# A change to a kernel

A Trainium2 kernel in Tile. Each change is traced through the code before it is run; then its result is given, and at the end why.

## The inputs

From the reference program:

~~~python
D_MODEL = 1024
BATCH = 1
SEQ = 512
DEPTH = 2
HEAD_DIM = 64
ROPE_THETA = 10000.0
NORM_EPS = 1e-6
PLE_DIM = 256
BLOCK = 128
A_HEADS = 8
IDX_HEADS = 8
IDX_DIM = 64
TOPK_MAX = 256
B_HEADS = 8
B_KV_HEADS = 2
B_WINDOW = 128
C_HEADS = 8
C_PATTERNS = ((128, 1), (512, 4), (2048, 16))
D_HEADS = 4
D_QK_DIM = 64
D_V_DIM = 128
A_WIDTH = A_HEADS * HEAD_DIM
B_WIDTH = B_HEADS * HEAD_DIM
C_WIDTH = C_HEADS * HEAD_DIM
D_WIDTH = D_HEADS * D_V_DIM
EVEN_SPLITS = (A_WIDTH, HEAD_DIM, HEAD_DIM, IDX_HEADS * IDX_DIM, IDX_DIM, IDX_HEADS, A_WIDTH,
               B_WIDTH, B_KV_HEADS * HEAD_DIM, B_KV_HEADS * HEAD_DIM, B_WIDTH)
ODD_SPLITS = (C_WIDTH, C_WIDTH, C_WIDTH, C_WIDTH,
              D_HEADS * 2 * D_QK_DIM, D_HEADS * 2 * D_QK_DIM, D_WIDTH, D_WIDTH)
kernel_name = 'hybrid_dsa_swa_dilated_diff_trunk'
~~~

The reference program's inputs, by name, type and shape:

~~~text
x: float32 [1, 512, 1024]
p: float32 [2, 1, 512, 256]
norm_gain: float32 [2, 1024]
w_in_even: float32 [1, 1024, 3016]
w_out_even: float32 [1, 1024, 1024]
a_q_gain: float32 [1, 64]
a_k_gain: float32 [1, 64]
idx_k_gain: float32 [1, 64]
b_q_gain: float32 [1, 64]
b_k_gain: float32 [1, 64]
b_sinks: float32 [1, 8]
w_in_odd: float32 [1, 1024, 4096]
w_out_odd: float32 [1, 1024, 1024]
c_q_gain: float32 [1, 64]
c_k_gain: float32 [1, 64]
d_q_gain: float32 [1, 64]
d_k_gain: float32 [1, 64]
d_lambda_q1: float32 [1, 64]
d_lambda_k1: float32 [1, 64]
d_lambda_q2: float32 [1, 64]
d_lambda_k2: float32 [1, 64]
d_subln_gain: float32 [1, 128]
ple_norm_gain: float32 [2, 1024]
w_ple_gate: float32 [2, 1024, 1024]
w_ple_proj: float32 [2, 256, 1024]
~~~

## The kernel

This version passes the check below.

~~~python
import math
from contextlib import ExitStack
import numpy as np
import concourse.bass as bass
import concourse.tile as tile
from concourse import mybir
from concourse._compat import with_exitstack
F32 = mybir.dt.float32
F32R = mybir.dt.float32r
AF = mybir.ActivationFunctionType
ALU = mybir.AluOpType
AX = mybir.AxisListType
P = 128
T = 512
NT = T // P
D = 1024
NK = D // P
HD = 64
EPS = 1e-6
BIG = 1.0e30
GONE = -3.0e38
BOOST = 0
NA = True
VECS = ("a_q_gain", "a_k_gain", "idx_k_gain", "b_q_gain", "b_k_gain", "c_q_gain", "c_k_gain", "d_q_gain", "d_k_gain",
        "d_lambda_q1", "d_lambda_k1", "d_lambda_q2", "d_lambda_k2")
CPACK = 1792
TOPK = 128
IDX_SCALE = 512.0 ** -0.5
LAMBDA_INIT = 0.8 - 0.6 * math.exp(-0.3)
EVEN = dict(aq=0, ak=512, av=576, iq=640, ik=1152, iw=1216, ag=1224, bq=1736, bk=2248, bv=2376, bg=2504)
ODD = dict(cq=0, ck=512, cv=1024, cg=1536, dq=2048, dk=2560, dv=3072, dg=3584)
@with_exitstack
def tile_trunk(ctx: ExitStack, tc: tile.TileContext, a: dict, out: bass.AP):
    nc = tc.nc
    PSUM = bass.MemoryType.PSUM
    const = ctx.enter_context(tc.tile_pool(name="const", bufs=1))
    sb = ctx.enter_context(tc.tile_pool(name="sb", bufs=2))
    ps = ctx.enter_context(tc.tile_pool(name="ps", bufs=1, space=PSUM))
    cnt = [0]
    def uid(s):
        cnt[0] += 1
        return f"{s}{cnt[0]}"
    def s_bank():
        return ps.tile([P, 512], F32, name=uid("sk"), tag="sk", bufs=2)
    def t_bank():
        return ps.tile([P, 512], F32, name=uid("tk"), tag="tk", bufs=1)
    def mm_bank():
        return ps.tile([P, 512], F32, name=uid("mm"), tag="mm", bufs=4)
    def o_bank():
        return ps.tile([P, 512], F32, name=uid("ob"), tag="ob", bufs=1)
    def slot(shape, dt=F32):
        return sb.tile(shape, dt, name=uid("slot"), tag="slot", bufs=5)
    def tmp(shape=(P, 512), tag="t", bufs=4, dt=F32):
        return sb.tile(list(shape), dt, name=uid(tag), tag=tag, bufs=bufs)
    def tiny(n, tag="tiny", bufs=8):
        return sb.tile([P, n], F32, name=uid(tag), tag=f"{tag}{n}", bufs=bufs)
    X = const.tile([P, NT, D], F32, name="X")
    def load_x(t):
        nc.sync.dma_start(out=X[:, t, :], in_=a["x"][0, t * P:(t + 1) * P, :])
    def gain_tile(src):
        g = sb.tile([P, D], F32, name=uid("gain"), tag="gain", bufs=1)
        nc.sync.dma_start(out=g, in_=src.partition_broadcast(P))
        return g
    cpack = const.tile([P, CPACK], F32, name="cpack")
    ident = const.tile([P, P], F32, name="ident")
    cs = cpack[:, 0:256].rearrange("p (t d) -> p t d", t=NT)
    sn = cpack[:, 256:512].rearrange("p (t d) -> p t d", t=NT)
    mcausal = cpack[:, 512:1024]
    mwin = cpack[:, 1024:1280]
    mdil = cpack[:, 1280:1792]
    vpack = const.tile([P, len(VECS) * HD + 8], F32, name="vpack")
    mhalf = const.tile([P, 8], F32, name="mhalf")
    nc.vector.memset(mhalf, -0.5)
    def vec(name):
        i = VECS.index(name)
        return vpack[:, i * HD:(i + 1) * HD]
    sinkp = vpack[:, len(VECS) * HD:]
    AT = const.tile([P, 2, NK, T], F32R, name="AT")
    Y = const.tile([P, NK, T], F32, name="Y")
    def hilo(hi, lo, src):
        nc.scalar.copy(out=hi, in_=src)
        nc.vector.tensor_tensor(out=lo, in0=src, in1=hi.bitcast(F32), op=ALU.subtract)
    def load_w(parts, kts):
        raws = []
        n = sum(w for _, w in parts)
        for kt in kts:
            raw = sb.tile([P, 512], F32, name=uid("raw"), tag="raw", bufs=4)
            o = 0
            for src, w in parts:
                nc.sync.dma_start(out=raw[:, o:o + w], in_=src[kt * P:(kt + 1) * P, :])
                o += w
            raws.append((kt, raw[:, :n]))
        return raws, n
    def split_w(raws_n):
        raws, n = raws_n
        pieces = []
        for kt, raw in raws:
            w2 = sb.tile([P, 2, 512], F32R, name=uid("w2"), tag="w2", bufs=8)
            hilo(w2[:, 0, :n], w2[:, 1, :n], raw)
            pieces.append((kt, w2))
        return pieces, n
    def weights(parts, kts):
        out_ = []
        for kt in kts:
            with tc.high_priority(offset=BOOST):
                ps_, n = split_w(load_w(parts, [kt]))
            out_ += ps_
        return out_, n
    gated = {}
    PASSES = ((0, 0), (0, 1), (1, 0))
    def proj_tok(pieces_n, evac, tiles=range(NT), order="kt", act=None):
        pieces, n = pieces_n
        act = AT if act is None else act
        banks = {}
        last = len(pieces) - 1
        def mms(t, i):
            kt, w2 = pieces[i]
            for c, (xa, wa) in enumerate(PASSES):
                nc.tensor.matmul(banks[t][:, :n], act[:, xa, kt, t * P:(t + 1) * P], w2[:, wa, :n],
                                 start=(i == 0 and c == 0), stop=(i == last and c == 2))
        if order == "kt":
            for t in tiles:
                banks[t] = mm_bank()
            for i in range(last + 1):
                for t in tiles:
                    mms(t, i)
            for t in tiles:
                evac(t, banks[t])
        else:
            for t in tiles:
                banks[t] = mm_bank()
                for i in range(last + 1):
                    mms(t, i)
                evac(t, banks[t])
    def proj_gate(pieces_n, y0, done):
        pieces, n = pieces_n
        banks = [mm_bank() for _ in range(4)]
        last = len(pieces) - 1
        for i, (kt, w2) in enumerate(pieces):
            for m in range(4):
                for c, (xa, wa) in enumerate(PASSES):
                    nc.tensor.matmul(banks[m], w2[:, wa, m * P:(m + 1) * P], AT[:, xa, kt, :],
                                     start=(i == 0 and c == 0), stop=(i == last and c == 2))
        d = done * P
        for m in range(4):
            y = Y[:, y0 + m, :]
            th = tmp()
            nc.scalar.activation(out=th, in_=banks[m], func=AF.Tanh, scale=0.5)
            if done:
                nc.vector.scalar_tensor_tensor(out=th[:, :d], in0=th[:, :d], scalar=1.0, in1=banks[m][:, :d],
                                               op0=ALU.add, op1=ALU.mult)
            if done < NT:
                nc.vector.scalar_tensor_tensor(out=y[:, d:], in0=th[:, d:], scalar=1.0, in1=banks[m][:, d:],
                                               op0=ALU.add, op1=ALU.mult)
            if done:
                nc.vector.tensor_tensor(out=y[:, :d], in0=y[:, :d], in1=th[:, :d], op=ALU.mult)
        gated[y0] = True
    def rs_pow(ss, n, eps):
        e = tiny(n)
        nc.gpsimd.tensor_scalar(out=e, in0=ss, scalar1=1.0, scalar2=eps, op0=ALU.mult, op1=ALU.add)
        rs = tiny(n)
        nc.gpsimd.tensor_tensor(out=rs, in0=e, in1=mhalf[:, :n], op=ALU.pow)
        return rs
    def norm_tile(t, g):
        h = sb.tile([P, D], F32, name=uid("h"), tag="h", bufs=1)
        ss = tiny(1)
        nc.scalar.activation(out=h, in_=X[:, t, :], func=AF.Square, scale=1.0 / 32.0, accum_out=ss)
        rs = rs_pow(ss, 1, EPS)
        for half in range(2):
            c = slice(half * 512, half * 512 + 512)
            nc.vector.scalar_tensor_tensor(out=h[:, c], in0=X[:, t, c], scalar=rs[:, 0:1], in1=g[:, c],
                                           op0=ALU.mult, op1=ALU.mult)
            b = s_bank()
            for i in range(4):
                kt = half * 4 + i
                nc.tensor.transpose(b[:, i * P:(i + 1) * P], h[:, kt * P:(kt + 1) * P], ident)
            hs = slice(half * 4, half * 4 + 4)
            bv = b.rearrange("p (k n) -> p k n", k=4)
            hilo(AT[:, 0, hs, t * P:(t + 1) * P], AT[:, 1, hs, t * P:(t + 1) * P], bv)
    def rope_gain(name, qscale):
        tab = sb.tile([P, 2, NT, HD], F32, name=uid("tab"), tag="tab", bufs=3)
        rope_table(tab[:, 0], tab[:, 1], name, qscale)
        return tab
    def rope_table(tabc, tabs, name, qscale):
        g = vec(name)
        nc.vector.scalar_tensor_tensor(out=tabc, in0=cs, scalar=qscale,
                                       in1=g.unsqueeze(1).to_broadcast([P, NT, HD]), op0=ALU.mult, op1=ALU.mult)
        for half in range(2):
            lo, other = half * 32, 32 - half * 32
            nc.vector.scalar_tensor_tensor(out=tabs[:, :, lo:lo + 32], in0=sn[:, :, lo:lo + 32], scalar=qscale,
                                           in1=g[:, other:other + 32].unsqueeze(1).to_broadcast([P, NT, 32]),
                                           op0=ALU.mult, op1=ALU.mult)
    def rope(raw, nh, tabc, tabs, normed):
        if normed:
            sq = tmp()
            nc.scalar.activation(out=sq[:, :nh * HD], in_=raw, func=AF.Square)
            ss = tiny(nh)
            nc.vector.tensor_reduce(out=ss, in_=sq[:, :nh * HD].rearrange("p (h d) -> p h d", h=nh),
                                    axis=AX.X, op=ALU.add)
            rs = rs_pow(ss, nh, HD * EPS)
        else:
            rs = None
        t1 = tmp()
        t2 = tmp()
        nc.vector.tensor_tensor(out=t1[:, :nh * HD].rearrange("p (h d) -> p h d", h=nh),
                                in0=raw.rearrange("p (h d) -> p h d", h=nh), in1=tabc, op=ALU.mult)
        nc.vector.tensor_tensor(out=t2[:, :nh * HD].rearrange("p (h s d) -> p h s d", h=nh, s=2),
                                in0=raw.rearrange("p (h s d) -> p h s d", h=nh, s=2)[:, :, ::-1, :],
                                in1=tabs.rearrange("p h (s d) -> p h s d", s=2), op=ALU.mult)
        nc.vector.tensor_tensor(out=t1[:, :nh * HD], in0=t1[:, :nh * HD], in1=t2[:, :nh * HD], op=ALU.add)
        return t1, rs
    def head_evac(dst, tab, normed=True):
        def evac(t, bank):
            raw = tmp(tag="raww", bufs=2)
            nc.scalar.copy(out=raw, in_=bank)
            bc = [P, 8, HD]
            y, rs = rope(raw, 8, tab[0][:, t, :].unsqueeze(1).to_broadcast(bc),
                         tab[1][:, t, :].unsqueeze(1).to_broadcast(bc), normed)
            if normed:
                nc.vector.tensor_tensor(out=y.rearrange("p (h d) -> p h d", h=8),
                                        in0=y.rearrange("p (h d) -> p h d", h=8),
                                        in1=rs.unsqueeze(2).to_broadcast(bc), op=ALU.mult)
            b = t_bank()
            for i in range(4):
                nc.tensor.transpose(b[:, i * P:(i + 1) * P], y[:, i * P:(i + 1) * P], ident)
            nc.scalar.copy(out=dst[:, :, t * P:(t + 1) * P], in_=b.rearrange("p (k n) -> p k n", k=4))
        return evac
    def exp_rows(bank, o, n, mask, init, nm, den):
        pr = sb.tile([P, 512], F32, name=uid("pr"), tag="pr", bufs=6)
        nc.vector.tensor_tensor_reduce(out=pr[:, :n], in0=bank[:, o:o + n], in1=mask, scale=1.0,
                                       scalar=init, op0=ALU.add, op1=ALU.min, accum_out=nm)
        nc.scalar.activation(out=pr[:, :n], in_=pr[:, :n], func=AF.Exp, scale=-1.0, bias=nm,
                             accum_out=den)
        return pr
    def probs_t(prs, nkb):
        outs = []
        groups = [[0, 1]] if nkb * len(prs) <= 4 and len(prs) == 2 else [[j] for j in range(len(prs))]
        for grp in groups:
            b = t_bank()
            o = 0
            pt = sb.tile([P, 512], F32, name=uid("pt"), tag="pt", bufs=2)
            for j in grp:
                mine = []
                for kb in range(nkb):
                    nc.tensor.transpose(b[:, o:o + P], prs[j][:, kb * P:(kb + 1) * P], ident)
                    mine.append(pt[:, o:o + P])
                    o += P
                outs.append(mine)
            nc.scalar.copy(out=pt[:, :o], in_=b[:, :o])
        return outs
    def scores(qT, kT, p, qb, key0, n, hk):
        outs = []
        for j in range(2):
            bank = s_bank()
            off = 0
            rows = slice(64 * j, 64 * j + 64)
            nc.tensor.matmul(bank[:, off:off + n], qT[rows, p, qb * P:(qb + 1) * P],
                             kT(hk + j)[rows, key0 * P:key0 * P + n], start=True, stop=True)
            outs.append((bank, off))
        return outs
    def attend(qb, key0, qT, kT, V, mask, y0, sink=None, norm_act=False):
        nkb = qb + 1 - key0
        n = nkb * P
        ob = o_bank()
        for p in range(4):
            prs = []
            nm = tiny(2, tag="nm")
            den = tiny(2, tag="den")
            for j, (bank, off) in enumerate(scores(qT, kT, p, qb, key0, n, 2 * p)):
                h = 2 * p + j
                init = 3.0e38 if sink is None else sink[0][:, h:h + 1]
                prs.append(exp_rows(bank, off, n, mask[:, :n], init, nm[:, j:j + 1], den[:, j:j + 1]))
            if sink is not None:
                es = tiny(2, tag="es")
                nc.vector.tensor_tensor(out=es, in0=nm, in1=sink[1][:, 2 * p:2 * p + 2], op=ALU.add)
                nc.scalar.activation(out=es, in_=es, func=AF.Exp)
                nc.vector.tensor_tensor(out=den, in0=den, in1=es, op=ALU.add)
            r = tiny(2, tag="r")
            nc.vector.reciprocal(out=r, in_=den)
            for j in range(2):
                if norm_act:
                    nc.scalar.activation(out=prs[j][:, :n], in_=prs[j][:, :n], func=AF.Copy, scale=r[:, j:j + 1])
                else:
                    nc.vector.tensor_scalar(out=prs[j][:, :n], in0=prs[j][:, :n], scalar1=r[:, j:j + 1],
                                            scalar2=None, op0=ALU.mult)
            pts = probs_t(prs, nkb)
            for kb in range(nkb):
                for j in range(2):
                    nc.tensor.matmul(ob[64 * j:64 * j + 64, p * P:(p + 1) * P], V(2 * p + j, key0 + kb),
                                     pts[j][kb], start=(kb == 0), stop=(kb == nkb - 1))
        put_y(y0, qb, ob, 0.5)
    def put_y(y0, qb, bank, scale):
        ys = Y[:, y0:y0 + 4, qb * P:(qb + 1) * P]
        bv = bank.rearrange("p (k n) -> p k n", k=4)
        if gated.get(y0):
            nc.vector.scalar_tensor_tensor(out=ys, in0=bv, scalar=scale, in1=ys, op0=ALU.mult, op1=ALU.mult)
        else:
            nc.scalar.activation(out=ys, in_=bv, func=AF.Copy, scale=scale)
    def split_y(m):
        hilo(AT[:, 0, m, :], AT[:, 1, m, :], Y[:, m, :])
    def add_x(col):
        def evac(t, bank):
            nc.vector.tensor_tensor(out=X[:, t, col:col + 512], in0=X[:, t, col:col + 512], in1=bank, op=ALU.add)
        return evac
    def ple_pT(layer):
        pT = slot([P, 2, 2, T], F32R)
        for t in range(NT):
            pt_ = tmp()
            nc.sync.dma_start(out=pt_[:, :256], in_=a["p"][layer, 0, t * P:(t + 1) * P, :])
            b = t_bank()
            for i in range(2):
                nc.tensor.transpose(b[:, i * P:(i + 1) * P], pt_[:, i * P:(i + 1) * P], ident)
            bv = b[:, :256].rearrange("p (k n) -> p k n", k=2)
            hilo(pT[:, 0, :, t * P:(t + 1) * P], pT[:, 1, :, t * P:(t + 1) * P], bv)
        return pT
    def ple_half(layer, pT, c):
        pw = slot([P, NT, 512])
        wp = weights([(a["w_ple_proj"][layer][:, c * 512:(c + 1) * 512], 512)], range(2))
        def evac(t, bank):
            nc.scalar.copy(out=pw[:, t, :], in_=bank)
        proj_tok(wp, evac, act=pT)
        return pw
    def cols(w, o, n=512):
        return [(w[:, o:o + n], n)]
    def out_half(wout, y0, order):
        for c in range(2):
            w = weights(cols(wout, c * 512), range(y0, y0 + 4))
            if c == 0:
                for m in range(y0, y0 + 4):
                    split_y(m)
            proj_tok(w, add_x(c * 512), order="kt" if c == 0 else order)
    def ple(layer, pws, last):
        for c in range(2):
            w = weights(cols(a["w_ple_gate"][layer], c * 512), range(NK))
            def evac(t, bank, c=c):
                th = tmp()
                nc.scalar.activation(out=th, in_=bank, func=AF.Tanh, scale=0.5)
                nc.vector.scalar_tensor_tensor(out=th, in0=th, scalar=1.0, in1=pws[c][:, t, :],
                                               op0=ALU.add, op1=ALU.mult)
                xs = X[:, t, c * 512:(c + 1) * 512]
                nc.vector.scalar_tensor_tensor(out=xs, in0=th, scalar=0.5, in1=xs, op0=ALU.mult, op1=ALU.add)
                if last:
                    nc.sync.dma_start(out=out[0, t * P:(t + 1) * P, c * 512:(c + 1) * 512], in_=xs)
            proj_tok(w, evac, order="tok")
    def causal(qb):
        return mcausal[:, (3 - qb) * P:]
    we = a["w_in_even"][0]
    def ecols(k):
        return cols(we, EVEN[k])
    load_x(1)
    nc.sync.dma_start(out=ident, in_=a["c_ident"])
    gain = gain_tile(a["norm_gain"][0])
    wiq = load_w(ecols("iq"), range(4))
    load_x(2)
    norm_tile(1, gain)
    wiq, n = split_w(wiq)
    for kt in range(4, 8):
        wiq += split_w(load_w(ecols("iq"), [kt]))[0]
    wiq = (wiq, n)
    load_x(3)
    nc.sync.dma_start(out=cpack, in_=a["c_pack"])
    load_x(0)
    nc.sync.dma_start(out=vpack, in_=a["c_vecs"].partition_broadcast(P))
    wsm = []
    for i in range(2):
        wr = slot([P, 4, 512])
        nc.sync.dma_start(out=wr[:, :, :456], in_=a["w_small"][i * 512:(i + 1) * 512, :].rearrange("(k p) n -> p k n", p=P))
        wsm.append(wr)
    for t in (2, 3, 0):
        norm_tile(t, gain)
    iqT = slot([P, 4, T])
    proj_tok(wiq, head_evac(iqT, (cs, sn), normed=False), order="tok", tiles=(1, 2, 3))
    wsmall = split_w(([(kt, wsm[kt // 4][:, kt % 4, :456]) for kt in range(NK)], 456))
    ktab = Y[:, 0:4, :].rearrange("p a (b h d) -> p (a b) h d", b=2, h=4).rearrange("p (u t) h d -> p u t h d", u=2)
    for i, (gname, sc) in enumerate((("a_k_gain", 8.0), ("idx_k_gain", 8.0 * IDX_SCALE), ("b_k_gain", 8.0),
                                     ("b_k_gain", 8.0))):
        rope_table(ktab[:, 0, :, i, :], ktab[:, 1, :, i, :], gname, sc)
    kTe = slot([P, 4, T])
    Ve = const.tile([P, NT, 200], F32, name="Ve")
    def small_evac(t, bank):
        raw = tmp(tag="raww", bufs=2)
        nc.scalar.copy(out=raw[:, :256], in_=bank[:, :256])
        nc.scalar.copy(out=Ve[:, t, :], in_=bank[:, 256:456])
        y, rs = rope(raw[:, :256], 4, ktab[:, 0, t], ktab[:, 1, t], True)
        z = tmp()
        nc.vector.tensor_tensor(out=z.rearrange("p (h u d) -> p h u d", h=4, u=2),
                                in0=y[:, :256].rearrange("p (h d) -> p h d", h=4).unsqueeze(2).to_broadcast([P, 4, 2, HD]),
                                in1=rs.unsqueeze(2).unsqueeze(3).to_broadcast([P, 4, 2, HD]), op=ALU.mult)
        b = t_bank()
        for i in range(4):
            nc.tensor.transpose(b[:, i * P:(i + 1) * P], z[:, i * P:(i + 1) * P], ident)
        nc.scalar.copy(out=kTe[:, :, t * P:(t + 1) * P], in_=b.rearrange("p (k n) -> p k n", k=4))
    proj_tok(wsmall, small_evac, order="kt")
    def index(qb):
        n = (qb + 1) * P
        acc = sb.tile([P, n], F32, name=uid("acc"), tag=f"acc{qb}", bufs=1)
        for h in range(8):
            b = s_bank()
            rows = slice(64 * (h % 2), 64 * (h % 2) + 64)
            nc.tensor.matmul(b[:, :n], iqT[rows, h // 2, qb * P:(qb + 1) * P], kTe[rows, 1, :n],
                             start=True, stop=True)
            rel = tmp()
            nc.scalar.activation(out=rel[:, :n], in_=b[:, :n], func=AF.Relu)
            w = Ve[:, qb, 192 + h:193 + h]
            if h == 0:
                nc.vector.scalar_tensor_tensor(out=acc[:, :n], in0=rel[:, :n], scalar=w, in1=causal(qb),
                                               op0=ALU.mult, op1=ALU.subtract)
            else:
                nc.vector.scalar_tensor_tensor(out=acc[:, :n], in0=rel[:, :n], scalar=w, in1=acc[:, :n],
                                               op0=ALU.mult, op1=ALU.add)
        return acc
    def select(qb, acc):
        n = (qb + 1) * P
        for _ in range(TOPK // 8):
            m8 = tiny(8, tag="m8", bufs=2)
            nc.vector.max(out=m8, in_=acc[:, :n])
            nc.vector.match_replace(out=acc[:, :n], in_to_replace=m8, in_values=acc[:, :n], imm_value=GONE)
        nc.vector.tensor_scalar(out=acc[:, :n], in0=acc[:, :n], scalar1=0.5 * GONE, scalar2=BIG,
                                op0=ALU.is_gt, op1=ALU.mult)
        return acc
    tab_bq = rope_gain("b_q_gain", -1.0)
    tab_aq = rope_gain("a_q_gain", -1.0)
    sink = const.tile([P, 2, 8], F32, name="sink")
    nc.vector.tensor_copy(out=sink[:, 1, :], in_=sinkp)
    nc.vector.tensor_scalar(out=sink[:, 0, :], in0=sink[:, 1, :], scalar1=-1.0, scalar2=None, op0=ALU.mult)
    def attend_b(qb):
        k0 = max(0, qb - 1)
        attend(qb, k0, bqT, lambda h: kTe[:, 2 + h // 4, :], lambda h, kb: Ve[:, kb, 64 + 64 * (h // 4):128 + 64 * (h // 4)],
               mwin[:, 0:256] if qb else mwin[:, 128:256], 4, sink=(sink[:, 0, :], sink[:, 1, :]), norm_act=NA)
    def attend_a(qb, mask):
        attend(qb, 0, aqT, lambda h: kTe[:, 0, :], lambda h, kb: Ve[:, kb, 0:64], mask, 0, norm_act=NA)
    wbq = weights(ecols("bq"), range(NK))
    idx = {qb: index(qb) for qb in (1, 2, 3)}
    mA = {0: causal(0), 1: select(1, idx[1])}
    bqT = slot([P, 4, T])
    proj_tok(wbq, head_evac(bqT, (tab_bq[:, 0], tab_bq[:, 1])))
    waq = weights(ecols("aq"), range(NK))
    attend_b(0)
    attend_b(1)
    mA[2] = select(2, idx[2])
    aqT = slot([P, 4, T])
    proj_tok(waq, head_evac(aqT, (tab_aq[:, 0], tab_aq[:, 1])))
    wbg = weights(ecols("bg"), range(NK))
    attend_b(2)
    attend_b(3)
    attend_a(0, mA[0])
    attend_a(1, mA[1])
    mA[3] = select(3, idx[3])
    proj_gate(wbg, 4, 4)
    wag = weights(ecols("ag"), range(NK))
    attend_a(2, mA[2])
    proj_gate(wag, 0, 3)
    wo = a["w_out_even"][0]
    attend_a(3, mA[3])
    out_half(wo, 4, "kt")
    pT = ple_pT(0)
    pw0 = ple_half(0, pT, 0)
    pw1 = ple_half(0, pT, 1)
    pg = gain_tile(a["ple_norm_gain"][0])
    out_half(wo, 0, "tok")
    for t in range(NT):
        norm_tile(t, pg)
    gain = gain_tile(a["norm_gain"][1])
    ple(0, (pw0, pw1), False)
    for t in range(NT):
        norm_tile(t, gain)
    wd = a["w_in_odd"][0]
    def ocols(k):
        return cols(wd, ODD[k])
    tab_ck = rope_gain("c_k_gain", 8.0)
    tab_cq = rope_gain("c_q_gain", -1.0)
    tab_dk = rope_gain("d_k_gain", 8.0)
    tab_dq = rope_gain("d_q_gain", -1.0)
    lq = vpack[:, 9 * HD:13 * HD].rearrange("p (v d) -> p v d", v=4)
    lqv = lq.rearrange("p (u v) d -> p u v d", u=2)
    nc.vector.tensor_tensor(out=lqv[:, :, 0, :], in0=lqv[:, :, 0, :], in1=lqv[:, :, 1, :], op=ALU.mult)
    ld = const.tile([P, 2], F32, name="ld")
    nc.vector.tensor_reduce(out=ld, in_=lqv[:, :, 0, :], axis=AX.X, op=ALU.add)
    nc.scalar.activation(out=ld, in_=ld, func=AF.Exp)
    neglam = const.tile([P, 1], F32, name="neglam")
    nc.vector.tensor_tensor(out=neglam, in0=ld[:, 1:2], in1=ld[:, 0:1], op=ALU.subtract)
    nc.vector.tensor_scalar(out=neglam, in0=neglam, scalar1=-LAMBDA_INIT, scalar2=None, op0=ALU.add)
    subg = const.tile([P, 1], F32, name="subg")
    nc.sync.dma_start(out=subg, in_=a["d_subln_gain"][0].rearrange("(p o) -> p o", o=1))
    nc.vector.tensor_scalar(out=subg, in0=subg, scalar1=0.5 * (1.0 - LAMBDA_INIT) * 128.0 ** 0.5, scalar2=None, op0=ALU.mult)
    def v_evac(dst):
        def evac(t, bank):
            nc.scalar.copy(out=dst[:, t, :], in_=bank)
        return evac
    ckT = slot([P, 4, T])
    proj_tok(weights(ocols("ck"), range(NK)), head_evac(ckT, (tab_ck[:, 0], tab_ck[:, 1])), order="tok")
    cV = slot([P, NT, 512])
    proj_tok(weights(ocols("cv"), range(NK)), v_evac(cV))
    def attend_c(qb):
        attend(qb, 0, cqT, lambda h: ckT[:, h // 2, :], lambda h, kb: cV[:, kb, h * HD:(h + 1) * HD],
               mdil[:, (3 - qb) * P:], 0)
    def attend_d(qb):
        nkb = qb + 1
        n = nkb * P
        ob = o_bank()
        rr = tiny(8, tag="rr", bufs=3)
        for h in range(4):
            nm = tiny(2, tag="nm")
            den = tiny(2, tag="den")
            p1, p2 = [exp_rows(bank, off, n, causal(qb)[:, :n], 3.0e38, nm[:, j:j + 1], den[:, j:j + 1])
                      for j, (bank, off) in enumerate(scores(dqT, lambda x: dkT[:, x // 2, :], h, qb, 0, n, 2 * h))]
            nc.vector.reciprocal(out=rr[:, 2 * h:2 * h + 2], in_=den)
            kap = tiny(1, tag="kap")
            nc.vector.scalar_tensor_tensor(out=kap, in0=den[:, 0:1], scalar=neglam[:, 0:1],
                                           in1=rr[:, 2 * h + 1:2 * h + 2], op0=ALU.mult, op1=ALU.mult)
            nc.vector.scalar_tensor_tensor(out=p1[:, :n], in0=p2[:, :n], scalar=kap[:, 0:1], in1=p1[:, :n],
                                           op0=ALU.mult, op1=ALU.add)
            pts = probs_t([p1], nkb)[0]
            for kb in range(nkb):
                nc.tensor.matmul(ob[:, h * P:(h + 1) * P], pts[kb], dV[:, kb, h * P:(h + 1) * P],
                                 start=(kb == 0), stop=(kb == nkb - 1))
        ss = tiny(4, tag="ss4")
        od = tmp()
        for h in range(4):
            nc.scalar.activation(out=od[:, h * P:(h + 1) * P], in_=ob[:, h * P:(h + 1) * P], func=AF.Square,
                                 scale=rr[:, 2 * h:2 * h + 1], accum_out=ss[:, h:h + 1])
        rs = rs_pow(ss, 4, 128 * EPS)
        nc.vector.tensor_tensor(out=rs, in0=rs, in1=rr.rearrange("p (h c) -> p h c", c=2)[:, :, 0], op=ALU.mult)
        nc.vector.tensor_tensor(out=od.rearrange("p (h d) -> p h d", h=4), in0=ob.rearrange("p (h d) -> p h d", h=4),
                                in1=rs.unsqueeze(2).to_broadcast([P, 4, P]), op=ALU.mult)
        b = t_bank()
        for h in range(4):
            nc.tensor.transpose(b[:, h * P:(h + 1) * P], od[:, h * P:(h + 1) * P], ident)
        put_y(4, qb, b, subg[:, 0:1])
    wcq = weights(ocols("cq"), range(NK))
    gated.clear()
    cqT = slot([P, 4, T])
    proj_tok(wcq, head_evac(cqT, (tab_cq[:, 0], tab_cq[:, 1])))
    wdk = weights(ocols("dk"), range(NK))
    attend_c(0)
    attend_c(1)
    dkT = slot([P, 4, T])
    proj_tok(wdk, head_evac(dkT, (tab_dk[:, 0], tab_dk[:, 1])))
    wdv = weights(ocols("dv"), range(NK))
    attend_c(2)
    dV = slot([P, NT, 512])
    proj_tok(wdv, v_evac(dV))
    wcg = weights(ocols("cg"), range(NK))
    attend_c(3)
    proj_gate(wcg, 0, 4)
    dqT = slot([P, 4, T])
    proj_tok(weights(ocols("dq"), range(NK)), head_evac(dqT, (tab_dq[:, 0], tab_dq[:, 1])))
    wdg = weights(ocols("dg"), range(NK))
    wo = a["w_out_odd"][0]
    attend_d(0)
    attend_d(1)
    attend_d(2)
    proj_gate(wdg, 4, 3)
    attend_d(3)
    out_half(wo, 0, "kt")
    pT = ple_pT(1)
    pw0 = ple_half(1, pT, 0)
    pw1 = ple_half(1, pT, 1)
    pg = gain_tile(a["ple_norm_gain"][1])
    out_half(wo, 4, "tok")
    for t in range(NT):
        norm_tile(t, pg)
    ple(1, (pw0, pw1), True)
def _constants():
    half = HD // 2
    inv = np.float32(10000.0) ** (-np.arange(half, dtype=np.float32) / np.float32(half))
    ang = np.arange(T, dtype=np.float32)[:, None] * inv[None, :].astype(np.float32)
    cos, sin = np.cos(ang).astype(np.float32), np.sin(ang).astype(np.float32)
    p = np.arange(P)[:, None]
    c = np.arange(T)[None, :]
    delta = 3 * P + p - c
    causal = np.where(delta >= 0, 0.0, BIG).astype(np.float32)
    mult = (delta <= 128).astype(np.int64) + (delta % 4 == 0) + (delta % 16 == 0)
    ok = (delta >= 0) & (mult > 0)
    dilated = np.where(ok, -np.log(np.maximum(mult, 1)), BIG).astype(np.float32)
    dist = p + P - np.arange(2 * P)[None, :]
    window = np.where((dist >= 0) & (dist < 128), 0.0, BIG).astype(np.float32)
    def by_tile(m):
        return np.concatenate([m, m], axis=1).reshape(NT, P, HD).transpose(1, 0, 2).reshape(P, NT * HD)
    sgn = np.concatenate([-sin, sin], axis=1).reshape(NT, P, HD).transpose(1, 0, 2).reshape(P, NT * HD)
    pack = np.concatenate([by_tile(cos), sgn, causal, window, dilated], axis=1)
    return {"c_ident": np.eye(P, dtype=np.float32), "c_pack": np.ascontiguousarray(pack.astype(np.float32))}
def _layout(host):
    w = host["w_in_even"][0]
    parts = (("ak", 64), ("ik", 64), ("bk", 128), ("av", 64), ("bv", 128), ("iw", 8))
    more = {
        "w_small": np.ascontiguousarray(np.concatenate([w[:, EVEN[k]:EVEN[k] + n] for k, n in parts], axis=1)),
        "c_vecs": np.ascontiguousarray(np.concatenate([host[k][0] for k in VECS] + [host["b_sinks"][0]])),
    }
    kept = {k: v for k, v in host.items() if k not in VECS and k != "b_sinks"}
    return {**kept, **more, **_constants()}
def kernel(**inputs):
    import concourse.bacc as bacc
    from concourse.bass_utils import run_bass_kernel_spmd
    nc = bacc.Bacc("TRN2", target_bir_lowering=False, num_devices=1)
    host = {k: np.ascontiguousarray(v) for k, v in inputs.items()}
    host = _layout(host)
    arrays, aps = {}, {}
    for name, arr in host.items():
        arrays[f"in_{name}_dram"] = arr
        aps[name] = nc.dram_tensor(f"in_{name}_dram", arr.shape, mybir.dt.from_np(arr.dtype), kind="ExternalInput").ap()
    out = nc.dram_tensor("out_0_dram", (1, T, D), F32, kind="ExternalOutput").ap()
    with tile.TileContext(nc) as tc:
        tile_trunk(tc, aps, out)
    r = run_bass_kernel_spmd(nc, [arrays], core_ids=[0])
    return r.results[0]["out_0_dram"]
~~~

## The check

Each version is built for the chip and then run in the instruction-level simulator with its race detector on. The run must end, and the outputs must be finite and agree with the reference within bounds. A version can fail by a data race, a semaphore race, a deadlock, NaN or inf, wrong values, a read of memory that it has not written, or a refusal by the build. The simulator fills memory that was never written with NaN and refuses most reads of bytes that still belong to an earlier tile. Tile gives a tile its slot at its first write; tiles of one tag take their slots in the order in which the code first writes them, while other ready work may be reordered; a deadlock over slots is found when the kernel is built.

## Change 1, to the kernel above

~~~diff
--- before.py
+++ after.py
@@ -1,3 +1,4 @@
+import heapq
 import math
 from contextlib import ExitStack
 import numpy as np
@@ -10,6 +11,8 @@
 AF = mybir.ActivationFunctionType
 ALU = mybir.AluOpType
 AX = mybir.AxisListType
+PSUM = bass.MemoryType.PSUM
+DRAM = bass.MemoryType.DRAM
 P = 128
 T = 512
 NT = T // P
@@ -20,6 +23,7 @@
 BIG = 1.0e30
 GONE = -3.0e38
 BOOST = 0
+ATT = 0
 NA = True
 VECS = ("a_q_gain", "a_k_gain", "idx_k_gain", "b_q_gain", "b_k_gain", "c_q_gain", "c_k_gain", "d_q_gain", "d_k_gain",
         "d_lambda_q1", "d_lambda_k1", "d_lambda_q2", "d_lambda_k2")
@@ -29,10 +33,139 @@
 LAMBDA_INIT = 0.8 - 0.6 * math.exp(-0.3)
 EVEN = dict(aq=0, ak=512, av=576, iq=640, ik=1152, iw=1216, ag=1224, bq=1736, bk=2248, bv=2376, bg=2504)
 ODD = dict(cq=0, ck=512, cv=1024, cg=1536, dq=2048, dk=2560, dv=3072, dg=3584)
+class _Engine:
+    def __init__(self, program, name):
+        self.program, self.name = program, name
+    def __getattr__(self, method):
+        def call(*args, **kw):
+            self.program.add(self.name, method, args, kw)
+        return call
+class Program:
+    ENGINES = ("tensor", "vector", "scalar", "gpsimd", "sync")
+    LATENCY = {("scalar", "vector"): 141, ("scalar", "tensor"): 240, ("vector", "scalar"): 128, ("vector", "tensor"): 235,
+               ("tensor", "scalar"): 197, ("tensor", "vector"): 196, ("gpsimd", "vector"): 60, ("gpsimd", "scalar"): 60,
+               ("vector", "gpsimd"): 155, ("scalar", "gpsimd"): 61, ("vector", "vector"): 70, ("scalar", "scalar"): 70,
+               ("gpsimd", "gpsimd"): 96, ("tensor", "tensor"): 0}
+    def __init__(self, tc):
+        self.tc = tc
+        for e in self.ENGINES:
+            setattr(self, e, _Engine(self, e))
+        self.calls, self.cost, self.after = [], [], []
+        self.touched, self.users, self.rings, self.gate, self.bytes = {}, {}, {}, {}, {}
+    @staticmethod
+    def _region(ap):
+        row = 1
+        for n in ap.tensor.shape[1:]:
+            row *= n
+        start, offset = divmod(ap.offset, row)
+        grain = 64 if row > 256 else 1
+        at = np.array([offset])
+        for step, n in list(ap.ap)[1:]:
+            if step:
+                at = (at[:, None] + np.arange(n) * step).ravel()
+        return ap.tensor.name, start, start + ap.ap[0][1], frozenset((at // grain).tolist())
+    @staticmethod
+    def _elements(ap):
+        n = 1
+        for _, c in list(ap.ap)[1:]:
+            n *= c
+        return n
+    def _price(self, engine, method, reads, writes):
+        n = max([self._elements(x) for x in writes] + [self._elements(x) for x in reads if x.space != DRAM] + [1])
+        if engine == "sync":
+            return 450
+        if engine == "gpsimd":
+            return 300 + 165 * n if method == "tensor_tensor" else 162
+        psum = any(x.space == PSUM for x in reads)
+        pointers = sum(self._elements(x) == 1 for x in reads) if n > 1 else 0
+        if engine == "scalar":
+            return (51 if psum else 93) + 0.834 * n + 93 * (pointers + len(writes) - 1)
+        if engine == "vector":
+            tensors = sum(self._elements(x) > 1 for x in reads)
+            fast = method == "tensor_scalar" and not psum
+            return 69 + (0.52 if fast else 1.042) * n + 61 * pointers
+        n = self._elements(writes[0])
+        if method == "transpose":
+            return 107
+        if reads[0].dtype == F32R:
+            return max(107, 0.422 * n)
+        return (134 / 128 if writes[0].ap[0][1] == 64 else 218 / 128) * n
+    def add(self, engine, method, args, kw):
+        i = len(self.calls)
+        self.calls.append((engine, method, args, kw))
+        aps = [(k, x) for k, x in list(enumerate(args)) + list(kw.items()) if isinstance(x, bass.AP)]
+        writes = [x for k, x in aps if k in (0, "out", "accum_out") and x.space != DRAM]
+        reads = [x for k, x in aps if k not in (0, "out", "accum_out") and x.space != DRAM]
+        self.cost.append(self._price(engine, method, reads, writes))
+        if engine == "sync":
+            self.bytes[i] = 4 * P * max(self._elements(x) for x in reads + writes)
+        after = set()
+        found = [(self._region(x), w) for w, xs in ((False, reads), (True, writes)) for x in xs]
+        for (name, p0, p1, at), w in found:
+            for j, v, q0, q1, there in self.touched.setdefault(name, []):
+                if (w or v) and p0 < q1 and q0 < p1 and not at.isdisjoint(there):
+                    after.add(j)
+        for (name, p0, p1, at), w in found:
+            old = self.touched[name]
+            if w:
+                old[:] = [o for o in old if not (p0 <= o[2] and o[3] <= p1 and o[4] <= at)]
+            old.append((i, w, p0, p1, at))
+        for x in reads + writes:
+            tile_ = x.tensor
+            if tile_.name not in self.users:
+                bufs, names = self.rings.setdefault(str(tile_.cap_key), (tile_.bufs or tile_.tag_meta.bufs, []))
+                self.gate[tile_.name] = self.users[names[-bufs]] if len(names) >= bufs else []
+                self.users[tile_.name] = []
+                names.append(tile_.name)
+            if after.isdisjoint(self.users[tile_.name]):
+                after.update(self.gate[tile_.name])
+            self.users[tile_.name].append(i)
+        after.discard(i)
+        self.after.append(after)
+    def order(self):
+        n = len(self.calls)
+        then = [[] for _ in range(n)]
+        left = [len(a) for a in self.after]
+        for i, a in enumerate(self.after):
+            for j in a:
+                then[j].append(i)
+        free = dict.fromkeys(self.ENGINES, 0.0)
+        ready = {e: [] for e in self.ENGINES}
+        later = {e: [] for e in self.ENGINES}
+        earliest = [0.0] * n
+        dma = 0.0
+        for i in range(n):
+            if not left[i]:
+                heapq.heappush(later[self.calls[i][0]], (0.0, i))
+        out = []
+        while len(out) < n:
+            t, e = min((max(free[e], 0.0 if ready[e] else later[e][0][0]), e) for e in self.ENGINES
+                       if ready[e] or later[e])
+            while later[e] and later[e][0][0] <= t:
+                heapq.heappush(ready[e], heapq.heappop(later[e])[1])
+            i = heapq.heappop(ready[e])
+            out.append(i)
+            end = free[e] = t + self.cost[i]
+            if e == "sync":
+                dma = max(dma, t + 600) + self.bytes[i] / 360.0
+                end = dma + 900
+            for j in then[i]:
+                earliest[j] = max(earliest[j], end + self.LATENCY.get((e, self.calls[j][0]), 100))
+                left[j] -= 1
+                if not left[j]:
+                    heapq.heappush(later[self.calls[j][0]], (earliest[j], j))
+        self.makespan = max(free.values())
+        return out
+    def issue(self):
+        nc = self.tc.nc
+        et = mybir.EngineType
+        with self.tc.manual_schedule(engines={et.PE, et.DVE, et.Activation, et.Pool, et.SP}):
+            for i in self.order():
+                engine, method, args, kw = self.calls[i]
+                getattr(getattr(nc, engine), method)(*args, **kw)
 @with_exitstack
 def tile_trunk(ctx: ExitStack, tc: tile.TileContext, a: dict, out: bass.AP):
-    nc = tc.nc
-    PSUM = bass.MemoryType.PSUM
+    nc = Program(tc)
     const = ctx.enter_context(tc.tile_pool(name="const", bufs=1))
     sb = ctx.enter_context(tc.tile_pool(name="sb", bufs=2))
     ps = ctx.enter_context(tc.tile_pool(name="ps", bufs=1, space=PSUM))
@@ -102,8 +235,7 @@
     def weights(parts, kts):
         out_ = []
         for kt in kts:
-            with tc.high_priority(offset=BOOST):
-                ps_, n = split_w(load_w(parts, [kt]))
+            ps_, n = split_w(load_w(parts, [kt]))
             out_ += ps_
         return out_, n
     gated = {}
@@ -561,6 +693,7 @@
     for t in range(NT):
         norm_tile(t, pg)
     ple(1, (pw0, pw1), True)
+    nc.issue()
 def _constants():
     half = HD // 2
     inv = np.float32(10000.0) ** (-np.arange(half, dtype=np.float32) / np.float32(half))
~~~

### Trace

**Step 1. The hunks.**
- Imports: `heapq`, module-level `PSUM` and `DRAM`, and an unused `ATT`.
- `_Engine`/`Program`: a recorder. Each `nc.<engine>.<method>` is stored, dependencies are derived from AP regions and from a ring per tag, a list scheduler orders the calls, and `issue()` replays them under `tc.manual_schedule` on five engines.
- `nc = Program(tc)` replaces `tc.nc`. Pools, tags, bufs and shapes are unchanged.
- `weights` loses `tc.high_priority(offset=BOOST)`, with `BOOST = 0`.
- `nc.issue()` becomes the last line of the body.

**Step 2. Are all calls replayed while the pools are open?** The pools are entered on `ctx`, which closes after the body returns. `nc.issue()` is inside the body, so they are open. No recorded method's return value is used; every call is a statement. `gated`, `uid` and `cnt` act at record time, which is the old program order. Nothing is lost here.

**Step 3. Are operands classified correctly?** Writes are keys `0`, `out` and `accum_out`. `matmul(banks[t][:, :n], ...)`, `transpose(b[...], ...)` and `memset(mhalf, -0.5)` use position 0; the others use `out=`. `nm` and `den` pass as `accum_out`. Pointer operands (`scalar`, `scalar1`, `bias`, `scale`) and `in_to_replace`, `in_values` fall into reads. DRAM operands are dropped; DRAM inputs are only read, and each `out` block is written once. Whether a whole tile such as `ident` is a `bass.AP`, and the attributes `cap_key`, `tag_meta` and `manual_schedule`, are not printed, so no fault is drawn from them.

**Step 4. Is a hazard missed by `_region`?** Rows come from `tensor.shape[1:]`. For `Y[:, y0 + m, :]` the row is 4096 and the offset within it is `(y0+m)*512`. Broadcast dims have step 0 and are skipped; the `::-1` view walks a negative step from its offset. Flooring to grain 64 only merges neighbours, which adds edges. For `ob[64:128, ...]`, `start` is 64 and the partition test separates it correctly from 0..63.

Could pruning lose an edge? A write drops older entries only if they lie inside its partitions and grains. Those entries overlapped by the same test, so the new write already depends on them. A later access reaches them through that write. RAW, WAR and WAW over bytes are kept, and replay is topological because every edge goes to a smaller index.

**Step 5. Slots.** Tile k of a ring takes `gate = users[names[-bufs]]`. Any call that does not depend directly on an earlier user of the tile receives the gate, so a second independent writer does too; for instance the p=1 matmul into `ob`.

Run `slot`, bufs 5, in first-touch order: wsm0, wsm1, iqT, kTe, bqT, aqT, pT, pw0, pw1, ckT, cV, cqT, dkT, dV, dqT, pT, pw0, pw1. The first gated one is aqT (index 5), on wsm0, whose splits are long recorded. A middle one is pw1 (8), on kTe, last read in `attend_a(3)`, recorded before. dqT (14) gates on ckT, last read by `attend_c(3)`, before. The last, pw1 (17), gates on dkT, finished by `attend_d(3)`. So each gate list is complete when it is copied.

Could the reorder write tile k+1 before tile k and exhaust the slots? Each ring position has at most one live tile at any prefix of the replay, so at most `bufs` are live. Tile allocates from a free pool at first write, so a slot whose users were all issued earlier exists. That closes the slot deadlock under free-pool allocation.

**Step 6. Hidden PSUM state.** Bytes are not everything: the Trainium skill's PSUM page says a `first_mm` matmul clears the written bits of the whole bank over the quadrants written, so an open group there would then overwrite instead of add. `attend` puts four p-groups in one `ob` bank, columns `p*P`, and the recorder sees those columns as independent. Can p=1's `start=True` fall between p=0's kb=0 and kb=1?

For qb=3, `nkb=4`: each j has its own `t_bank` and one copy `pt[:, :o]` feeding all four kb. After kb=0 is popped at t, `free` is t+cost and kb=1's `earliest` is that same end plus latency 0, since its remaining inputs (the same copy, V) are ready. `later[...] <= t` moves it into `ready`, and the heap pops the lowest index. kb=1 of p=0 precedes all of p=1.

Could p=1 instead start first, and p=0 then break into it with its lower index? `tk` has bufs=1, so the next transposes are gated on the previous bank's copy; probability copies happen in order p=0 before p=1. Scores for p=1 may run ahead, but not these copies. With `nkb<=2`, one copy serves both j. j=0 and j=1 lie in quadrants 0–1 and 2–3, so their interleaving is harmless.

Is V ready early enough? `Ve` comes with `kTe`; cV is recorded before cq, dV before dq, and lower indices win on each engine. A late V block would need to lag its q projection and softmax; the order gives no such lag.

**Step 7. The other accumulations.** `attend_d` has four h groups in one bank on all 128 partitions; each h uses one `t_bank` copy for all kb, so the argument repeats. `proj_tok` and `proj_gate` use one group per bank, and each matmul overwrites the same region, forming a WAW chain of 24 (or 6, 12) in order. Scores and index use one matmul per bank. Transposes do not accumulate.

**Step 8. Semaphores and collisions.** Replay still goes through Tile, which generates semaphores from the issued order and serializes same-bank pairs across engines. No manual wait was removed; the removed priority block had offset 0. Row-half scores use separate `s_bank` tiles.

**Step 9. Scheduler arithmetic.** Costs affect order only. DMA calls always have an SBUF side, so the `max` for `bytes` is nonempty. `order()` always finds a ready or later call because the graph is acyclic. `end` for DMA is only a model; actual waiting is Tile's.

**Step 10. Weighing.** The riskiest access is the `start=True` matmul of a later p or h in a shared `ob` bank. It is closed by `bufs=1` on `tk` together with the lowest-index `heapq.heappop(ready[e])`. Slot reordering is next, closed by the ring gate. The remaining doubt is builder behaviour under `manual_schedule`. The forecast is a pass.

Verdict before the run: it passes the check (chance of passing: 83 in 100).

### Result

The version deadlocked.

~~~text
DeadlockException: Deadlock detected!
Tile tab868_940 (needed by I-2032, InstTensorScalarPtr from kernel.py::165) is waiting for a slot of tag 'tab' of pool 'sb' (bufs=3); all of that tag's slots are held by tab109_180, tab110_181, tab865_937.
Tile raw125_197 (needed by I-2056, InstDMACopy from kernel.py::165) is waiting for a slot of tag 'raw' of pool 'sb' (bufs=4); all of that tag's slots are held by raw117_189, raw119_191, raw121_193, raw123_195.
Tile mm195_267 (needed by I-2115, InstMatmult from kernel.py::165) is waiting for a slot of tag 'mm' of pool 'ps' (bufs=4); all of that tag's slots are held by mm69_140, mm70_141, mm71_142, mm72_143.
If the tiles on a line above must be live at the same time, raise bufs= for their tag or give some of them another tag.
  line 736, in kernel: with tile.TileContext(nc) as tc:
~~~

## Trying a fix

The message's first line says that `tab868` has no slot while `tab109`, `tab110` and `tab865` hold all three. By `uid`, these are `tab_dq`, `tab_bq`, `tab_aq` and `tab_ck`. The four odd `rope_gain` calls are recorded together. At `tab_dq`'s first write, `names[-bufs]` is `tab_ck`, but `self.users` has only its table writes: `head_evac` for `ck` is recorded later. `after.update(self.gate[tile_.name])` therefore misses those reads. `order()` can issue `tab_dq` early, while `tab_cq` and `tab_dk` still wait for the two even tables. The blocked Vector queue likely leaves the `raw` and `mm` tiles unreleased too. The trace checked only `slot` for complete gate lists. Tag by tag, every other predecessor is fully recorded before its successor. A repair can record `tab_ck`'s last read before `tab_dq`'s first write; moving that one call does so without extra SBUF.

~~~diff
--- before.py
+++ after.py
@@ -603,5 +603,4 @@
     tab_cq = rope_gain("c_q_gain", -1.0)
     tab_dk = rope_gain("d_k_gain", 8.0)
-    tab_dq = rope_gain("d_q_gain", -1.0)
     lq = vpack[:, 9 * HD:13 * HD].rearrange("p (v d) -> p v d", v=4)
     lqv = lq.rearrange("p (u v) d -> p u v d", u=2)
@@ -622,4 +621,5 @@
     ckT = slot([P, 4, T])
     proj_tok(weights(ocols("ck"), range(NK)), head_evac(ckT, (tab_ck[:, 0], tab_ck[:, 1])), order="tok")
+    tab_dq = rope_gain("d_q_gain", -1.0)
     cV = slot([P, NT, 512])
     proj_tok(weights(ocols("cv"), range(NK)), v_evac(cV))
~~~

`tab_dq` now gates on every read of `tab_ck`, and `tab_cq` and `tab_dk` gate on complete lists for the even tables, so three slots suffice. The lambda product overwrites `vpack` only from column `9 * HD`, leaving `d_q_gain` at index 7 intact. SBUF use is unchanged. The deadlock stopped the build, so a race or a wrong accumulation order in the replay could still be hidden behind it. The gates and mm rings argue against both. Chance of passing: 80 in 100.

The patched version passed the check.

The run confirms that the incomplete gate on `tab_dq` was the fault. It does not test the Vector queue link to `raw` and `mm`, and the patched version was not run on a chip. The patch cures the fault: `tab_dq` now follows the last reads of `tab_ck`. The rule in `add` stays open to the same slip and could be mended in `order()`.

## Why change 1 failed

The rule comes from the check's text and the recorder's code: a replayed order must not hold the calls that free a slot behind the first write that waits for it, and a dependency on a slot is complete only when the old tile's last user is in it. Before the change, Tile chose the order itself. It took the first writes of a tag in code order, so the fourth odd table waited its turn while the `ck` projection and other ready work went ahead.

On a chip. The build stops while the instructions are being ordered, so no program exists and nothing reaches a chip.

The trace in hindsight. Step 5 went wrong. It walked only tag `slot`, where each old tile's users were already recorded, and concluded "each gate list is complete when it is copied". It also asserted for every ring that "Each ring position has at most one live tile at any prefix of the replay". Tag `tab` breaks both, and the printed order of the four `rope_gain` calls against `head_evac(ckT, (tab_ck[:, 0], tab_ck[:, 1]))` shows it.

Step 10 rests on that ring gate: it calls slot reordering "closed by the ring gate", which it was not for `tab`. Step 6's worry about shared `ob` banks was not the fault; the patched version leaves the heap selection there unchanged.

To carry over. When a change records calls and replays them in its own order, walk the first touches of every tag against its `bufs`, and check that each slot dependency includes users of the old tile recorded after the new tile's first touch.
